# A change to a kernel

A Trainium2 kernel in Tile. Each change is traced through the code before it is run; then its result is given, and at the end why.

## The inputs

From the reference program:

~~~python
D_MODEL = 1024
BATCH = 1
SEQ = 2048
DEPTH = 1
DEC_BATCH = 8
DEC_SEQ = 16
PAST_LEN = 512
CHUNK = 64
HEAD_DIM = 64
N_FOX = 6
N_RWKV = 6
N_MEM = 4
W_FOX = N_FOX * HEAD_DIM
W_RWKV = N_RWKV * HEAD_DIM
W_MEM = N_MEM * HEAD_DIM
D_MIX = W_FOX + W_RWKV + W_MEM
N_MEM_TOK = 256
LORA_W = 32
LORA_A = 32
Q_BLOCK = 128
NORM_EPS = 1e-6
GN_EPS = 64e-5
FOX_COLS = 4 * W_FOX + N_FOX
RWKV_COLS = 4 * W_RWKV + LORA_W + LORA_A
MEM_COLS = 2 * W_MEM
N_IN = FOX_COLS + RWKV_COLS + MEM_COLS
kernel_name = "fox_rwkv7_memxattn_streaming_step"
_drawn_inputs = setup_inputs
def setup_inputs(seed: int = 0) -> dict:
    key = jax.random.key(seed)
    ks = iter(jax.random.split(key, 48))
    def nrm(shape, s=1.0):
        return s * jax.random.normal(next(ks), shape, jnp.float32)
    def gain(shape):
        return 1.0 + 0.05 * nrm(shape)
    return {
        "x_prompt": nrm((BATCH, SEQ, D_MODEL)),
        "x_sample": nrm((DEC_BATCH, DEC_SEQ, D_MODEL)),
        "mem_prompt": nrm((BATCH, N_MEM_TOK, D_MODEL)),
        "cache_fox_k": nrm((DEPTH, DEC_BATCH, PAST_LEN, N_FOX, HEAD_DIM)),
        "cache_fox_v": nrm((DEPTH, DEC_BATCH, PAST_LEN, N_FOX, HEAD_DIM)),
        "cache_fox_logf": jax.nn.log_sigmoid(2.0 + nrm((DEPTH, DEC_BATCH, PAST_LEN, N_FOX))),
        "cache_mem_k": nrm((DEPTH, DEC_BATCH, N_MEM_TOK, N_MEM, HEAD_DIM)),
        "cache_mem_v": nrm((DEPTH, DEC_BATCH, N_MEM_TOK, N_MEM, HEAD_DIM)),
        "state_rwkv": nrm((DEPTH, DEC_BATCH, N_RWKV, HEAD_DIM, HEAD_DIM), 0.3),
        "state_rwkv_shift": nrm((DEPTH, DEC_BATCH, 1, RWKV_COLS)),
        "norm_g": gain((DEPTH, D_MODEL)),
        "w_in": nrm((DEPTH, D_MODEL, N_IN), D_MODEL ** -0.5),
        "fox_q_g": gain((DEPTH, HEAD_DIM)),
        "fox_k_g": gain((DEPTH, HEAD_DIM)),
        "fox_b_f": 2.0 + 0.1 * nrm((DEPTH, N_FOX)),
        "rwkv_mu": jax.random.uniform(next(ks), (DEPTH, RWKV_COLS), jnp.float32, 0.1, 0.9),
        "rwkv_w0": -0.5 + 0.5 * nrm((DEPTH, W_RWKV)),
        "rwkv_w_up": nrm((DEPTH, LORA_W, W_RWKV), 0.3 * LORA_W ** -0.5),
        "rwkv_a0": 0.1 * nrm((DEPTH, W_RWKV)),
        "rwkv_a_up": nrm((DEPTH, LORA_A, W_RWKV), 0.5 * LORA_A ** -0.5),
        "rwkv_k_k": 0.85 + 0.05 * nrm((DEPTH, W_RWKV)),
        "rwkv_k_a": gain((DEPTH, W_RWKV)),
        "rwkv_r_k": 0.1 * nrm((DEPTH, W_RWKV)),
        "rwkv_gn_w": gain((DEPTH, W_RWKV)),
        "rwkv_gn_b": 0.01 * nrm((DEPTH, W_RWKV)),
        "mem_norm_g": gain((DEPTH, D_MODEL)),
        "w_mem_kv": nrm((DEPTH, D_MODEL, 2 * W_MEM), D_MODEL ** -0.5),
        "mem_q_g": gain((DEPTH, HEAD_DIM)),
        "mem_k_g": gain((DEPTH, HEAD_DIM)),
        "w_out": nrm((DEPTH, D_MIX, D_MODEL), D_MIX ** -0.5),
    }
def setup_inputs(seed=0):
    import zlib
    import numpy as np
    out = dict(_drawn_inputs(seed))
    spreads = {}
    factors = {'cache_fox_logf': 3.513,
     'fox_q_g': 21.475,
     'rwkv_k_k': 89.248,
     'rwkv_gn_w': 4.286,
     'rwkv_gn_b': 34.599,
     'mem_q_g': 21.369}
    for name, (base, spread) in spreads.items():
        noise = np.random.default_rng([zlib.crc32(name.encode()), seed]).standard_normal(out[name].shape)
        drawn = base * np.exp(spread * noise) if base else spread * noise
        out[name] = __import__('jax').numpy.asarray(drawn.astype(out[name].dtype))
    for name, factor in factors.items():
        out[name] = (out[name] * factor).astype(out[name].dtype)
    return out
~~~

## The kernel

This version passes the check below. Parts that the changes do not touch are left out, as marked.

~~~python
import collections
import math
from contextlib import ExitStack
import concourse.bass as bass
import concourse.tile as tile
from concourse import mybir
from concourse._compat import with_exitstack
F32 = mybir.dt.float32
F32R = mybir.dt.float32r
BF16 = mybir.dt.bfloat16
AF = mybir.ActivationFunctionType
ALU = mybir.AluOpType
AX = mybir.AxisListType
D = 1024
KC = 8
XKB = 8
VGP = 0
FIN = 1
MX = 0
OUT = 1
SAMP = ((0, 2), (1, 2), (2, 2))
# ... lines 22 to 28 stand in the diff
X0, X3, X1, X2 = 0.02, 0.35, 0.6, 0.8
CUT = ((0, 3, 5, 8), (0, 3, 5, 8), (0, 3, 5, 8), (0, 2, 4, 8))
TP = 2048
NT = 2176
NTT = 17
FQ, FK, FV, FG = 0, 384, 768, 1158
RW = 1542
LORA = RW + 1152
RG = RW + 1216
MQ, MG = 3142, 3398
EPS = 1e-6
GN_EPS = 64e-5
C0 = math.exp(-0.5)
NEG = -1.0e30
V_G, V_MG, V_MU, V_W0, V_A0, V_KK, V_KA, V_RK, V_GNW, V_GNB = 0, 8, 16, 29, 32, 35, 38, 41, 44, 47
NV = 50
@with_exitstack
def kernel_body(ctx: ExitStack, tc: tile.TileContext, I: dict, O: dict):
    nc = tc.nc
    V, S, G, PE, SY = nc.vector, nc.scalar, nc.gpsimd, nc.tensor, nc.sync
    VG = G if VGP else V
    def mm(out, lhsT, rhs, start=True, stop=True):
        PE.matmul(out, lhsT, rhs, start=start, stop=stop, skip_group_check=True)
    def tt(e, out, a, b, op):
        e.tensor_tensor(out=out, in0=a, in1=b, op=op)
    def stt(out, a, s, b, op0, op1):
        V.scalar_tensor_tensor(out=out, in0=a, scalar=s, in1=b, op0=op0, op1=op1)
    def ts(e, out, a, s1, s2, op0, op1):
        e.tensor_scalar(out=out, in0=a, scalar1=s1, scalar2=s2, op0=op0, op1=op1)
    def bc(ap, shape):
        while len(ap.shape) < len(shape):
            ap = ap.unsqueeze(len(ap.shape))
        return ap.to_broadcast(shape)
    M, A_, SUB, MAX = ALU.mult, ALU.add, ALU.subtract, ALU.max
    pools = _Pools(tc)
# ... lines 64 to 77 left out
    ident = ct("ident", [128, 128])
    SY.dma_start(ident, I["ident"])
    vec = ct("vec", [128, NV])
# ... lines 81 to 96 left out
    np_d = dt("np_d", [48, 512])
    def rsqrt_small(out, ssum, n, scale, eps):
        ts(V, out, ssum, scale, eps, M, A_)
        tt(G, out, out, mhalf[:, :n], ALU.pow)
    with ExitStack() as p1:
        c1 = pools(p1, "c1")
        def c1t(name, shape, dtype=F32):
            return c1.tile(shape, dtype, tag=name, name=name)
# ... lines 105 to 110 stand in the diff
        vh = c1t("vh", [128, 24])
        HW0, HA0, NKK, HKK, HKA, OHKA, GW5, GB5 = 0, 3, 6, 9, 12, 15, 18, 21
        for dst, src, s1, s2 in ((HW0, V_W0, 0.5, 0.0), (HA0, V_A0, 0.5, 0.0), (NKK, V_KK, -1.0, 0.0),
                                 (HKK, V_KK, 0.5, 0.0), (HKA, V_KA, 0.5, 0.0), (OHKA, V_KA, -0.5, 1.0),
                                 (GW5, V_GNW, 0.5, 0.0), (GB5, V_GNB, 0.5, 0.0)):
            ts(V, vh[:, dst:dst + 3], vec[:, src:src + 3], s1, s2, M, A_)
        WUP = c1t("WUP", [96, 2, 384], F32R)
        shp = c1t("shp", [128, 13, 8])
        SY.dma_start(shp, I["shiftT"])
        tt(V, shp, shp, bc(vec[:, V_MU:V_MU + 13], [128, 13, 8]), M)
        sho = c1t("sho", [128, 13, 9])
        carry = c1t("carry", [128, 13])
        V.memset(carry, 0.0)
        LW = c1t("LW", [96, 2, 640], F32R)
        ST = c1t("ST", [128, 3, 64])
        V.memset(ST, 0.0)
# ... lines 127 to 143 stand in the diff
        def wd_load(*parts, src="w_in"):
            where, n = [], 0
            for c0, w in parts:
                if where and where[-1][0] + where[-1][1] == c0:
                    where[-1][1] += w
                else:
                    where.append([c0, w, n])
                n += w
            key = (src, *parts)
            kept = split.get(key)
            if kept is None and src == "w_in":
# ... lines 155 to 174 left out
            out = pj.tile([128, 512], F32, tag="pj", name="pjd")
# ... lines 176 to 183 left out
        def prep_x(tok0, n, xtok, xT, gcol, tiles=None, between=lambda: None):
            nt = n // 128
# ... lines 186 to 191 left out
            for t0, t1 in ((0, 2), (2, 5)) if first else ((0, nt),):
                c0, c1 = 128 * t0, 128 * t1
                for t in range(t0, t1):
                    if first:
                        if t % 2 == 0:
                            two = rv.tile([128, 2, D], F32, tag="gm" if t < 4 else "su", name="xt", bufs=2 if t < 4 else 1)
                        xt = two[:, t % 2]
                    r0 = TP if t == 4 else tok0 + 128 * t
# ... lines 200 to 210 left out
                pb = pj.tile([128, 512], F32, tag="pj", name="pb")
# ... lines 212 to 216 left out
                for k in range(KC):
                    if not t0:
                        xk.append(tiles[k] if tiles else xs_.tile([128, 2, 640], F32R, tag="xk", name="xk", bufs=XKB))
# ... lines 220 to 226 left out
                            raw = rv.tile([128, 640], F32, tag=("bk", "bt")[k - 6], name="xraw")
# ... lines 228 to 264 left out
        def forget_cols(src, where):
# ... lines 266 to 268 left out
            pt = pj.tile([128, 512], F32, tag="pj", name="pf")
            for t in range(n // 128):
                PE.transpose(pt[:, 6 * t:6 * t + 6], sb[:, 128 * t:128 * t + 128], ident[64:70, 64:70])
            for a, m, r0 in where:
                t0, t1, nt = a // 128, r0 // 128, m // 128
                tt(V, fl[:, t1:t1 + nt, :], pt[:, 6 * t0:6 * (t0 + nt)].rearrange("p (t h) -> p t h", h=6),
                   bf_b.unsqueeze(1).to_broadcast([128, nt, 6]), A_)
        def lora_in(hl, xk, blocks, it, tok0):
            xs, xss = shifted(hl, 0, 64, 12, xk, blocks, it, "l", 6, tok0)
            for src, off, n in ((xs, 0, 512), (xss, 512, 128)):
                if src is None:
                    continue
                for j in range(2):
                    tmp = rw.tile([32, 512], F32, tag=("e1", "e3")[j], name="ltmp")[:, :n]
                    S.activation(tmp, src[32 * j:32 * j + 32, :n], AF.Identity if j else AF.Tanh)
                    hi = LW[0:32, j, off:off + n]
                    V.tensor_copy(hi, tmp)
# ... lines 286 to 297 stand in the diff
            col = lambda base: vh[:, base + p:base + p + 1]
            t_ = {}
            for nm in ("e1", "e2", "e3", "e5"):
# ... lines 301 to 306 stand in the diff
            za = ps.tile([128, 512], F32, tag="ra", name="za")
            mm(za[:, :n], WUP[:, 1, 128 * p:128 * (p + 1)], LW[:, 1, lo_:lo_ + n])
            S.activation(e3, za[:, :n], AF.Tanh, bias=col(HA0), scale=0.5)
            S.activation(e5, g, AF.Tanh, scale=0.5)
            gt = g
            stt(gt, e5, 1.0, g, A_, M)
            ts(V, e1, e1, 0.5, 0.5, M, A_)
            V.tensor_tensor_scan(e2, reset[:, 512:640] if sample else reset[:, 0:512], e1, 0.0, M, A_)
            wx = WX[0][:, :nseg * (seg + 1)].rearrange("p (s t) -> p s t", t=seg + 1)
            V.memset(wx[:, :, 0:1], 1.0)
            S.activation(wx[:, :, 1:seg + 1], seg3(e2), AF.Exp, scale=-C0)
            S.activation(iw, e2, AF.Exp, scale=C0)
# ... lines 319 to 358 stand in the diff
            S.copy(eh, e1)
            tt(G, el, e1, eh.bitcast(F32), SUB)
            mm(pbn[:, :n], bones, eh, stop=False)
            mm(pbn[:, :n], bones, el, start=False)
            bv = rv.tile([128, 512], F32, tag="bv", name="bv", bufs=2)[:, :n]
            stt(bv, pbn[:, :n], 0.5, v, M, M)
            nl = 8 * nch
            xd = rv.tile([128, 8, 32], F32, tag="xd", name="xd", bufs=2)
            G.memset(xd[:, :nch], 0.0)
            blk = lambda t, h: t[4 * nch * h:4 * nch * (h + 1), :].rearrange("(c b) (i t) -> b i c t", b=4, t=16)
            ld = dt("ld", [64, 256], bufs=2)
            for h in range(2):
                for b in range(4):
                    r0 = 64 * h + 16 * b
                    SY.dma_start(blk(ld, h)[b], gm[r0:r0 + 16, h, :nch, 16 * b:16 * b + 16])
# ... lines 374 to 376 left out
            for t in range(1, 15):
                w = tmp[:nl, :t * (15 - t)].rearrange("p (a b) -> p a b", b=15 - t)
                tt(V, w, bc(yt[:, 0:t, t:t + 1], [nl, t, 15 - t]),
                   yt[:, t:t + 1, t + 1:].to_broadcast([nl, t, 15 - t]), M)
                tt(V, yt[:, 0:t, t + 1:], yt[:, 0:t, t + 1:], w, A_)
            V.memset(yt.rearrange("p a b -> p (a b)")[:, 0:256:17], 1.0)
            ld2 = dt("ld2", [64, 256], bufs=2)
            SY.dma_start(ld2[:nl, :], yt.rearrange("p a b -> p (a b)"))
            for h in range(2):
# ... lines 386 to 393 stand in the diff
                    V.memset(xtb[64 * h:64 * h + 32, :nch, 32:64], 0.0)
            else:
                xt_ = rv.tile([128, 8, 32], F32, tag="x1", name="x1")
                g1 = rv.tile([128, 8, 32], F32, tag="g1", name="g1")
                V.transpose(xt_, xd)
                gp = pg.tile([128, 16, 32], F32, tag="gr", bufs=2, name="gw")
                for c in range(nch):
                    for q in range(4):
                        qq = slice(32 * q, 32 * q + 32)
                        mm(gp[qq, c, :], gm[qq, q // 2, c, 32 * (q % 2):32 * (q % 2) + 32], xt_[qq, c, :])
                S.copy(g1, gp[:, 0:8, :])
                for c in range(nch):
                    for q in range(4):
                        qq = slice(32 * q, 32 * q + 32)
                        mm(gp[qq, 8 + c, :], g1[qq, c, :], xd[qq, c, :])
                stt(xd[:, :, 16:32], gp[:, 8:16, 16:32], first16, xd[:, :, 16:32], M, A_)
                V.transpose(xt_, xd)
                gp = pg.tile([128, 16, 32], F32, tag="gr", bufs=2, name="gx")
                for c in range(nch):
                    for a in (0, 64):
                        mm(gp[a + 32:a + 64, c, :], gm[a:a + 32, a // 64, c, 32:64], xt_[a:a + 32, c, :])
                for a in (0, 64):
                    S.copy(g1[a + 32:a + 64], gp[a + 32:a + 64, 0:8, :])
                for c in range(nch):
                    for a in (0, 64):
                        mm(gp[a:a + 32, 8 + c, :], g1[a + 32:a + 64, c, :], xd[a + 32:a + 64, c, :])
                for a in (0, 64):
                    S.copy(xtb[a:a + 32, :, 32:64], gp[a:a + 32, 8:16, :])
# ... lines 422 to 430 stand in the diff
                        z = bk[:, c, a, :].rearrange("p (s t) -> p s t", t=16)
# ... lines 432 to 568 stand in the diff
                    pt = pg.tile([128, 512], F32, tag="gr", bufs=2, name="pst")
                    for s in range(4):
                        PE.transpose(pt[0:64, 128 * s:128 * s + 128], so[:, c, s, :], ident)
                    sst = rv.tile([64, 4, 2, 64], F32, tag="gm", name="sst", bufs=2)
                    S.copy(sst, pt[0:64, :].rearrange("p (s h k) -> p s h k", h=2, k=64))
                    for h in range(2):
                        SY.dma_start(O["rs_s"][4 * c:4 * c + 4, 2 * p + h].rearrange("s v k -> v s k"), sst[:, :, h, :])
        turned = []
        def after(*step):
# ... lines 578 to 580 left out
            if step:
                turned.append(step)
        GAIN = {"q": qg8[:, 0, :], "m": qg8[:, 1, :], "k": gains[:, 0, :], "K": gains[:, 1, :], "v": None, "V": None}
        def rows(ap, t0, nt):
# ... lines 585 to 592 left out
        def normed(o_, whats):
            nt, nh = o_.shape[1], o_.shape[2]
            sq = sm.tile([128, 8, 64], F32, tag="nsq", name="nsq", bufs=1)[:, :nt * nh]
# ... lines 596 to 607 left out
        def put(out, parts, t0):
            nt, n = out.shape[1], len(parts)
# ... lines 610 to 621 left out
        def columns(parts):
            base = {"q": FQ, "k": FK, "v": FV, "m": MQ, "K": 0, "V": 256}
# ... lines 624 to 628 left out
                out = pj.tile([128, 2, 256], F32, tag="pj", name="pjt")
# ... lines 630 to 642 left out
        def turn(sb, off, nb, part, tok0):
            pt = pj.tile([128, 512], F32, tag="pj", name="ptok")
            for t in range(nb // 128):
                PE.transpose(pt[:, 128 * t:128 * t + 128], sb[:, 128 * t:128 * t + 128], ident)
            for a, m, r0 in spans(tok0, off, nb):
                put(pt[:, a:a + m].rearrange("p (t c) -> p t c", c=128), [part], r0 // 128)
# ... lines 649 to 656 left out
        def pair(xk, blocks, tok0, *two):
            at = lambda w, c: {"f": FG, "g": MG, "m": MQ}[w] + c
            hl = wd_load(*((at(w, c), 128) for w, c in two))
            for j, (w, c) in enumerate(two):
                if w == "m":
                    narrow(hl, 128 * j, (w, c), xk, blocks, tok0)
                else:
                    gate(hl, 128 * j, (fg_d if w == "f" else mg_d)[c:c + 128], xk, blocks, tok0)
        def constants():
            for dst, a, b in ((qg8, "fox_q_g", "mem_q_g"), (gains, "fox_k_g", "mem_k_g")):
                SY.dma_start(dst[:, 0, :], I[a].partition_broadcast(128))
                SY.dma_start(dst[:, 1, :], I[b].partition_broadcast(128))
            ts(V, qg8, qg8, 0.125, None, M, ALU.bypass)
            mg, mG = (x.rearrange("p a b -> p (a b)") for x in (maskG, I["maskG"]))
            for dst, src in ((bones, I["bones"]), (mg, mG), (reset[:, 0:512], I["reset"][:, 0:512]),
                             (reset[:, 512:640], I["reset"][:, 512:640])):
# ... lines 673 to 678 stand in the diff
                raw = xs_.tile([128, 512], F32, tag="xraw", name="uraw", bufs=3)[0:32, 0:384]
                SY.dma_start(raw, I[n])
                S.copy(WUP[0:32, j, :], raw)
                S.copy(WUP[32:64, j, :], WUP[0:32, j, :].bitcast(F32))
                tt(V, WUP[64:96, j, :], raw, WUP[0:32, j, :].bitcast(F32), SUB)
        def forget():
            tri = sm.tile([128, 2, 128], F32, tag="nsq", name="tri", bufs=1)
            SY.dma_start(tri, I["tri"])
            tl = sm.tile([128, 512], F32, tag="gth", name="forget")
            lf, *w = (tl[:, 102 * j:102 * j + 102] for j in range(4))
            flf = fl.rearrange("p t h -> p (t h)")
            ts(V, w[0], flf, -1.0, None, M, ALU.bypass)
            tt(V, w[0], w[0], flf, MAX)
            S.activation(w[0], w[0], AF.Exp, scale=-1.0)
            ts(V, w[1], w[0], 1.0, 2.0, M, A_)
            V.reciprocal(w[1], w[1])
# ... lines 695 to 705 left out
            pc = ps.tile([128, 512], F32, tag="ra", name="pc")
# ... lines 707 to 717 left out
            pn = ps.tile([128, 512], F32, tag="ra", name="pn")
            PE.transpose(pn[0:96, 0:128], nck.rearrange("p h t -> p (h t)"), ident)
            nr = sm.tile([96, 128], F32, tag="w4", name="nr", bufs=1)
# ... lines 721 to 723 left out
        def memory_x():
            tiles = [rw.tile([128, 2, 256], F32R, tag=t_, name="xm") for t_ in ("e1", "e2", "e3", "e5", "xsk", "xsr")]
            tiles.append(rv.tile([128, 2, 256], F32R, tag="xsg", name="xm", bufs=2))
            tiles.append(rv.tile([128, 2, 256], F32R, tag="bv", name="xm", bufs=2))
            memx.extend(prep_x(0, 256, I["mem"], I["memT"], V_MG, tiles))
        def last_columns():
            V.memset(sho[64:128, 12, :], 0.0)
            for c0 in range(0, 13, 4):
                cn = min(4, 13 - c0)
                pt = ps.tile([128, 512], F32, tag="ra", name="psh")
# ... lines 734 to 742 left out
        def finish():
            if waiting:
                scanned.append(rwkv_scan(*rwkv_mid(*waiting.pop())))
# ... lines 746 to 748 left out
        for it in range(4):
            samp = it == 0
            tok0, n = 512 * it, 640 if samp else 512
# ... lines 752 to 759 left out
            nt, t0 = n // 128, 4 * it
# ... lines 761 to 765 left out
            for p in range(3):
# ... lines 767 to 772 left out
                waiting.append(rwkv_in(p, *(cols[x][0] for x in "krvg"), False, tok0))
                if samp:
                    scols.append([cols[x][1] for x in "krvg"])
                if (it, p) in SAMP:
# ... lines 777 to 779 left out
                    waiting.append(rwkv_in(q, *scols[q], True, TP))
# ... lines 781 to 798 left out
        pt = ps.tile([128, 512], F32, tag="ra", name="pst")
        for p in range(3):
            PE.transpose(pt[0:64, 128 * p:128 * p + 128], ST[:, p, :], ident)
        sst = rv.tile([64, 6, 64], F32, tag="gm", name="sstp", bufs=2)
        S.copy(sst, pt[0:64, 0:384].rearrange("p (h k) -> p h k", k=64))
        SY.dma_start(O["rs_p"].rearrange("h v k -> v h k"), sst)
    with ExitStack() as p2:
# ... lines 806 to 838 left out
        def split_keys(k1, k2, src, n):
            src = src[:, :n]
# ... lines 841 to 844 left out
        def turned_in(src, n):
            t_ = c2.tile([128, 4, 128], F32, tag="tok", name="tok", bufs=3)[:, :n // 128]
            SY.dma_start(t_, src.rearrange("(t p) c -> p t c", p=128))
            pt = qa.tile([128, 512], F32, tag="pt", bufs=PTB, name="pt")
# ... lines 849 to 860 left out
        def fox_keys(U, hp):
            cs = slice(128 * hp, 128 * hp + 128)
            U["K1"], U["K2"], U["vt"] = [], [], []
            def block(g0):
# ... lines 865 to 867 left out
                pt = turned_in(k_d[gs, cs], 512)
# ... lines 869 to 879 left out
        def mem_keys(U, hp):
            cs = slice(128 * hp, 128 * hp + 128)
            def step():
                m = big("Km", F32R)
                U["vt"] = [values_in(m[:, 1024:1540], mv_d[:, cs], 2)]
                pt = turned_in(mk_d[:, cs], 256)
# ... lines 886 to 891 left out
        def queries(U, q, qsrc, qb, hp, fox):
            s_ = "" if fox else "m"
            def load():
                pt = turned_in(qsrc, 512)
# ... lines 896 to 902 left out
                for h in range(2):
                    src = pt[64 * h:64 * h + 64]
# ... lines 905 to 908 left out
            def fox_max(h, t, c0, nk):
                n = min(512, nk - c0)
                pm = qb_.tile([128, 512], F32, tag="pm", name="pm", bufs=PMB)
# ... lines 912 to 920 left out
                pm = qb_.tile([128, 512], F32, tag="pm", name="pm", bufs=PMB)
# ... lines 922 to 932 left out
                pr = qa.tile([128, 512], F32, tag="pt", bufs=PTB, name="pr")
# ... lines 934 to 957 left out
                pS = qc.tile([128, 512], F32, tag="pS", name="pS", bufs=PSB)
# ... lines 959 to 1018 left out
                R["gt"] = lt.tile([128, 512], F32, tag="gt", name="gt", bufs=1)
# ... lines 1020 to 1045 left out
                pt = qa.tile([128, 512], F32, tag="pt", bufs=PTB, name="pt3")
# ... lines 1047 to 1067 left out
                pS = qb_.tile([128, 512], F32, tag="pm", name="pS3", bufs=PMB)
# ... lines 1069 to 1075 left out
                    pN = qb_.tile([128, 512], F32, tag="pm", name="pN3", bufs=PMB)
# ... lines 1077 to 1090 left out
            def turn(h):
                PT = R["PT"] = R["D"][:, 1280:1920].rearrange("p (a b) -> p a b", b=128)
                for g0 in range(0, nall // 128, 4):
                    gn = min(4, nall // 128 - g0)
                    pt = qa.tile([128, 512], F32, tag="pt", bufs=PTB, name="pt3b")
                    for t in range(gn):
                        PE.transpose(pt[:, 128 * t:128 * t + 128], R["sb"][:, 128 * (g0 + t):128 * (g0 + t) + 128], ident)
                    S.copy(PT[:, g0:g0 + gn, :], pt[:, :128 * gn].rearrange("p (a b) -> p a b", b=128))
            def values(h):
                rr = slice(64 * h, 64 * h + 64)
                po = qa.tile([128, 512], F32, tag="pt", bufs=PTB, name="po3")
# ... lines 1102 to 1148 left out
                py = qa.tile([128, 512], F32, tag="pt", bufs=PTB, name="py")
# ... lines 1150 to 1179 left out
                py = qa.tile([128, 512], F32, tag="pt", bufs=PTB, name="py")
# ... lines 1181 to 1222 left out
        at, mix = 0, []
        def spread(steps, a, b, kind):
            mix.extend((a + (b - a) * (i + .5) / len(steps), kind, i, f) for i, f in enumerate(steps))
# ... lines 1226 to 1228 left out
        for j, (_, main, nend) in enumerate(units):
# ... lines 1230 to 1257 left out
_WEIGHTS = (0.0, 0.15, 0.3, 0.45)
_STAY = (0, 2500)
_LOOSE = ("pt", "pj")
# ... lines 1261 to 1263 left out
    def __call__(self, ctx, name, bufs=1, space=None):
        pool = ctx.enter_context(self.tc.tile_pool(name=name, bufs=bufs, **({"space": space} if space else {})))
# ... lines 1266 to 1272 left out
    for _, k in dims[1:]:
# ... lines 1274 to 1278 left out
        at = [off]
        for st, k in dims:
# ... lines 1281 to 1317 left out
        space = lambda a: str(getattr(a.tensor, "_space", ""))
# ... lines 1319 to 1375 left out
    history, deps, tiles, tile = {}, [], [], {}
    for k, i in enumerate(ins):
        use, dep = _touched(i), {}
# ... lines 1379 to 1397 left out
    ins, eng, cost, deps, tiles, tile = prog
# ... lines 1399 to 1432 left out
    for p, (space, below) in pools.below.items():
# ... lines 1434 to 1440 left out
        self.shape, self.free, self.base, self.last, self.turned, self.cells = None, {}, 0, -1e9, -1e9, {}
# ... lines 1442 to 1454 left out
        s, _ = self.starts(c, ready)
# ... lines 1456 to 1469 left out
def _schedule(prog, runs, over, weight, stay, loose=(), rank=None):
    ins, eng, cost, deps, tiles, tile = prog
    nodes, node = runs
    count = len(nodes)
    of = [eng[m[0]] for m in nodes]
    before = [sorted({node[j] for k in m for j in deps[k]} - {x}) for x, m in enumerate(nodes)]
# ... lines 1476 to 1493 left out
    after = [sorted({q for n in used[x] for q in over.get(pool[n], ())}) for x in range(count)]
    pooled, below, at, own = {}, [0] * count, 0, [0] * count
# ... lines 1496 to 1518 left out
    array, held = _Array(), {"DVE": [], "Pool": []}
    ready, end, done, start = [0] * count, [0] * count, [False] * count, [0] * count
    released, alive, wire, base, order = {}, set(), 0, 0, []
# ... lines 1522 to 1540 left out
    while len(order) < count:
# ... lines 1542 to 1563 left out
        _, _, x, e, s, r = best
# ... lines 1565 to 1583 left out
        else:
            wait = 0
            if e == "DVE" and c.shares:
                wait = max([b - s for a, b, z in held["Pool"][-4:] if a < s < b and (c.two or z.reads)], default=0)
            elif e == "Pool":
                wait = max([b - s for a, b, z in held["DVE"][-4:] if a < s < b and (z.two or c.reads)], default=0)
            free[e], end[x] = s + wait + c.own, s + wait + c.time
            if e == "Pool" or c.shares and e == "DVE":
                held[e].append((s + wait, free[e], c))
# ... lines 1593 to 1609 left out
    over, runs = _overlaps(pools, prog[-1]), _visits(prog)
    _, _, start = min((_schedule(prog, runs, over, w, stay, _LOOSE) for w in _WEIGHTS for stay in _STAY),
                      key=lambda x: x[0])
    at = {}
# ... lines 1614 to 1623 left out
    nc.cur_bb.bb.instructions = out + sorted(part, key=lambda x: at[x.name])
# ... lines 1625 to 1674 left out
    it, tt = np.meshgrid(i % 64, i % 64, indexing="ij")
    causal = np.where(i[None, :] < 64, it < tt, it <= tt)
    same = it // 16 == tt // 16
# ... lines 1678 to 1708 left out
~~~

## The check

Each version is built for the chip and then run in the instruction-level simulator with its race detector on. The run must end, and the outputs must be finite and agree with the reference within bounds. A version can fail by a data race, a semaphore race, a deadlock, NaN or inf, wrong values, a read of memory that it has not written, or a refusal by the build. The simulator fills memory that was never written with NaN and refuses most reads of bytes that still belong to an earlier tile. Tile gives a tile its slot at its first write; tiles of one tag take their slots in the order in which the code first writes them, while other ready work may be reordered; a deadlock over slots is found when the kernel is built.

## Change 1, to the kernel above

~~~diff
--- before.py
+++ after.py
@@ -22,7 +22,7 @@
 PMB, PSB, PB, HB, LB, LAG, NKB, BIG, POB, PTB = 2, 2, 2, 5, 5, 3, 4, 7, 1, 3
 PL = "G"
 FILL = 0
-WRAW, WHL = 2, 5
+WRAW, WHL = 2, 4
 PART = 0.8
 XW = -1
 XH = 0.98
@@ -105,6 +105,7 @@
         maskG = c1t("maskG", [128, 2, 128], BF16)
         reset = c1t("reset", [128, 640], BF16)
         bones = c1t("bones", [128, 128], F32R)
+        centre = c1t("centre", [128, 128])
         seqm = c1t("seqm", [128, 4])
         omu = c1t("omu", [128, 13])
         ts(V, omu, vec[:, V_MU:V_MU + 13], -1.0, 1.0, M, A_)
@@ -127,17 +128,17 @@
         AR0 = [c1t(f"AR0_{j}", [128, 2, 512]) for j in range(2)]
         WX = [c1t(f"WX_{j}", [128, 8 * 65]) for j in range(1)]
         XT = [c1t(f"XT_{j}", [128, 8, 64]) for j in range(2)]
-        sv = [c1t(f"sv_{j}", [128, 2, 8]) for j in range(2)]
         for j in range(2):
-            V.memset(sv[j], 1.0)
             G.memset(XT[j], 0.0)
+        AD = c1t("AD", [128, 8, 128])
+        G.memset(AD, 0.0)
         first16 = c1t("first16", [128, 1])
         rv = pools(p1, "rv")
         sm = pools(p1, "sm", bufs=2)
         rw = pools(p1, "rw")
         xs_ = pools(p1, "xs")
         ws = pools(p1, "ws", bufs=WHL)
-        pj = pools(p1, "pj", bufs=4, space=bass.MemoryType.PSUM)
+        pj = pools(p1, "pj", bufs=3, space=bass.MemoryType.PSUM)
         pg = pools(p1, "pg", bufs=2, space=bass.MemoryType.PSUM)
         ps = pools(p1, "ps", space=bass.MemoryType.PSUM)
         split = {}
@@ -286,12 +287,29 @@
                     V.tensor_copy(LW[64:96, j, off:off + n], hi.bitcast(F32))
                     tt(V, LW[32:64, j, off:off + n], tmp, hi.bitcast(F32), SUB)
         state = {"n": 0}
-        blocks8 = [(h, i, j) for h in range(2) for i in range(2) for j in range(2)]
+        quarters = [(0, 0), (1, 1), (0, 1), (1, 0)]
+        def at(h, a=0):
+            return slice(64 * (h ^ a), 64 * (h ^ a) + 64)
+        def per_head(sq, nt):
+            pss = ps.tile([128, 512], F32, tag="ra", name="pss")
+            for t in range(nt):
+                for j in range(2):
+                    mm(pss[64 * j:64 * j + 64, 2 * t:2 * t + 2], sq[:, 128 * t + 64 * j:128 * t + 64 * j + 64],
+                       bones[:, 0:128:64].bitcast(F32))
+            r = sm.tile([128, 8], F32, tag="inv", name="inv")[:, :2 * nt]
+            V.tensor_copy(r, pss[:, :2 * nt])
+            return r
+        def spread(r, nt, pool, tag):
+            out = pool.tile([128, 512], F32, tag=tag, name="spr")
+            for t in range(nt):
+                for h in range(2):
+                    mm(out[at(h), 128 * t:128 * t + 128], r[:, 2 * t + h:2 * t + h + 1].to_broadcast([128, 64]), ident)
+            return out[:, :128 * nt]
         def rwkv_in(p, k, r, v, g, sample, tok0):
             n, seg, nseg, nch = (128, 16, 8, 2) if sample else (512, 64, 8, 8)
             j = state["n"] % 2
             state["n"] += 1
-            ar, xtb, svt = AR0[j], XT[j], sv[j]
+            ar, xtb, nt = AR0[j], XT[j], n // 128
             lo_ = 512 if sample else 0
             seg3 = lambda ap: ap.rearrange("p (s t) -> p s t", t=seg)
             ch3 = lambda ap: ap.rearrange("p (c t) -> p c t", t=64)
@@ -301,6 +319,10 @@
                 t_[nm] = rw.tile([128, 512], F32, tag=nm, name=nm)[:, :n]
             e1, e2, e3, e5 = (t_[x] for x in ("e1", "e2", "e3", "e5"))
             iw = e2
+            S.activation(ar[:, 1, :n], k, AF.Square, scale=vec[:, V_KK + p:V_KK + p + 1])
+            inv = per_head(ar[:, 1, :n], nt)
+            V.tensor_scalar_max(inv, inv, 1e-24)
+            V.reciprocal(inv, inv)
             zw = ps.tile([128, 512], F32, tag="ra", name="zw")
             mm(zw[:, :n], WUP[:, 0, 128 * p:128 * (p + 1)], LW[:, 0, lo_:lo_ + n])
             S.activation(e1, zw[:, :n], AF.Tanh, bias=col(HW0), scale=0.5)
@@ -319,40 +341,26 @@
             wc = sm.tile([128, 8], F32, tag="wc", name="wc")
             V.tensor_copy(wc, wx[:, :, seg])
             stt(seg3(ar[:, 0, :n]), seg3(k), col(NKK), wx[:, :, 0:seg], M, M)
+            tt(V, ar[:, 0, :n], ar[:, 0, :n], spread(inv, nt, ps, "ra"), M)
             tt(V, seg3(ar[:, 1, :n]), seg3(r), wx[:, :, 1:seg + 1], M)
             ts(G, e5, e3, col(HKA), col(OHKA), M, A_)
             tt(G, e5, k, e5, M)
             stt(e3, e3, 1.0, iw, A_, M)
             bk = rv.tile([128, 8, 2, 64], F32, tag="bk", name="bk")
-            for h in range(2):
-                rr = slice(64 * h, 64 * h + 64)
-                stt(bk[rr, :nch, h, :], ch3(k[rr]), vh[rr, HKK + p:HKK + p + 1], ch3(e3[rr]), M, M)
-            for h in range(2):
-                rr = slice(64 * h, 64 * h + 64)
-                tt(V, bk[rr, :nch, 1 - h, :], ch3(e5[rr]), ch3(iw[rr]), M)
+            stt(bk[:, :nch, 0, :], ch3(k), vh[:, HKK + p:HKK + p + 1], ch3(e3), M, M)
+            tt(V, bk[:, :nch, 1, :], ch3(e5), ch3(iw), M)
             tt(G, e1, r, e5, M)
             S.activation(e1, e1, AF.Identity, scale=vec[:, V_RK + p:V_RK + p + 1])
-            S.activation(e3, k, AF.Square, scale=vec[:, V_KK + p:V_KK + p + 1])
-            pss = ps.tile([128, 512], F32, tag="ra", name="pss")
-            for c in range(nch):
-                mm(pss[0:64, 2 * c:2 * c + 2], e3[:, 64 * c:64 * c + 64], bones[:, 0:128:64].bitcast(F32))
-            for h in range(2):
-                rr = slice(64 * h, 64 * h + 64)
-                V.tensor_scalar_max(svt[rr, h, :nch], pss[0:64, h:2 * nch:2], 1e-24)
-                V.reciprocal(svt[rr, h, :nch], svt[rr, h, :nch])
             gm = rv.tile([128, 2, 8, 128], F32, tag="gm", name="gm", bufs=2)
             for c0 in range(0, nch, 4):
                 cn = min(4, nch - c0)
                 gp = [pg.tile([128, 4, 128], F32, tag="gr", bufs=2, name=f"gr{h}") for h in range(2)]
                 for c in range(c0, c0 + cn):
-                    for h in range(2):
-                        rr = slice(64 * h, 64 * h + 64)
-                        mm(gp[h][:, c - c0, :], bk[rr, c, :, :].rearrange("p a b -> p (a b)"),
-                           ar[rr, :, 64 * c:64 * c + 64])
-                for c in range(c0, c0 + cn):
-                    for h in range(2):
-                        stt(gm[:, h, c, :], gp[h][:, c - c0, :], svt[:, h, c:c + 1], maskG[:, 1 if sample else 0, :],
-                            M, M)
+                    for h, a in quarters:
+                        mm(gp[h][at(h, a), c - c0, :], bk[at(h), c, a, :], ar[at(h), :, 64 * c:64 * c + 64])
+                for h in range(2):
+                    tt(V, gm[:, h, c0:c0 + cn, :], gp[h][:, :cn, :],
+                       maskG[:, 1 if sample else 0, :].unsqueeze(1).to_broadcast([128, cn, 128]), M)
             pbn = ps.tile([128, 512], F32, tag="ra", name="pbn")
             eh = rw.tile([128, 512], F32R, tag="e2", name="eh")[:, :n]
             el = rw.tile([128, 512], F32R, tag="e3", name="el")[:, :n]
@@ -386,8 +394,8 @@
                 for b in range(4):
                     r0 = 64 * h + 16 * b
                     SY.dma_start(xd[r0:r0 + 16, :nch, 16 * (b % 2):16 * (b % 2) + 16], blk(ld2, h)[b])
-            return p, sample, n, nch, tok0, ar, xtb, xd, gm, wc, gt, bv, bk, svt, v
-        def rwkv_mid(p, sample, n, nch, tok0, ar, xtb, xd, gm, wc, gt, bv, bk, svt, v):
+            return p, sample, n, nch, tok0, ar, xtb, xd, gm, wc, gt, bv, bk, v
+        def rwkv_mid(p, sample, n, nch, tok0, ar, xtb, xd, gm, wc, gt, bv, bk, v):
             ch3 = lambda ap: ap.rearrange("p (c t) -> p c t", t=64)
             if sample:
                 for h in range(2):
@@ -422,9 +430,9 @@
             for q in range(4):
                 qq = slice(32 * q, 32 * q + 32)
                 S.copy(xtb[qq, :nch, 32 * (q % 2):32 * (q % 2) + 32], xd[qq, :nch, :])
-            for h in range(2):
-                rr = slice(64 * h, 64 * h + 64)
-                V.tensor_copy(gm[rr, h, :nch, 0:64], ch3(ar[rr, 0, :n]))
+            if sample:
+                for h in range(2):
+                    V.tensor_copy(gm[at(h), h, :nch, 0:64], ch3(ar[at(h), 0, :n]))
             for a in range(2):
                 if sample:
                     for c in range(nch):
@@ -432,137 +440,140 @@
                         tt(G, z, z, bc(wc[:, 4 * c:4 * c + 4], [128, 4, 16]), M)
                 else:
                     tt(G, bk[:, :, a, :], bk[:, :, a, :], bc(wc, [128, 8, 64]), M)
-            bt = rv.tile([128, 8, 2, 64], F32, tag="bt", name="bt")
+            bt = rv.tile([128, 2, 8, 64], F32, tag="bt", name="bt")
+            two = rv.tile([128, 2, 1024], F32, tag="su", name="su")
             if sample:
-                sS = rv.tile([128, 2176], F32, tag="su", name="sS")
-                y1 = sS[:, 2048:2176].rearrange("p (c v) -> p c v", v=64)
-                um_so, sS = (sS[:, 1024 * j:1024 * j + 1024].rearrange("p (c h s v) -> p c h s v", c=2, h=2, s=4)
-                             for j in (1, 0))
-                sU = rv.tile([128, 2, 2, 64], F32, tag="x1", name="sU")
+                sS, um_so = (two[:, j].rearrange("p (c h s v) -> p c h s v", c=2, h=2, s=4) for j in range(2))
+                uv = rv.tile([128, 2, 2, 64], F32, tag="x1", name="sU")
                 for h in range(2):
                     for c in range(2):
                         SY.dma_start(sS[64 * h:64 * h + 64, c, h, :, :],
                                      I["stateT"][4 * c:4 * c + 4, 2 * p + h].rearrange("s k v -> k s v"))
             else:
-                su = rv.tile([128, 9, 2, 2, 64], F32, tag="su", name="su")
-            for c0 in range(0, nch, 4):
-                cn = min(4, nch - c0)
-                pt = pg.tile([128, 512], F32, tag="gr", bufs=2, name="pbt")
-                for c in range(cn):
-                    PE.transpose(pt[:, 128 * c:128 * c + 128], bk[:, c0 + c, :, :].rearrange("p a b -> p (a b)"), ident)
-                tt(V, bt[:, c0:c0 + cn], pt[:, :128 * cn].rearrange("p (c h d) -> p c h d", h=2, d=64),
-                   bc(svt[:, :, c0:c0 + cn].rearrange("p h c -> p c h"), [128, cn, 2, 64]), M)
-            v3 = ch3(v)
-            for h, i, j in blocks8:
-                r0 = 64 - 64 * h + 32 * j
-                dst = (sU[:, :, h] if sample else su[:, 0:8, h, 0])[r0:r0 + 32, :, 32 * i:32 * i + 32]
-                V.transpose(dst, v3[64 * h + 32 * i:64 * h + 32 * i + 32, :, 32 * j:32 * j + 32])
+                uv = two[:, 0].rearrange("p (h c v) -> p h c v", h=2, v=64)
+                zr = two[:, 1].rearrange("p (c a v) -> p c a v", a=2, v=64)
+            turn = lambda to, src, h: mm(to, src, ident[at(h), at(h)])
+            pv = pg.tile([128, 8, 64], F32, tag="gr", bufs=2, name="pvt")
+            if not sample:
+                pa = pg.tile([128, 8, 64], F32, tag="gr", bufs=2, name="pat")
+            for c in range(nch):
+                for h in range(2):
+                    turn(pv[at(h, 1), c, :], v[at(h), 64 * c:64 * c + 64], h)
+                    if not sample:
+                        turn(pa[at(h), c, :], ar[at(h), 0, 64 * c:64 * c + 64], h)
             for h in range(2):
-                rr = slice(64 - 64 * h, 128 - 64 * h)
+                S.copy(uv[at(h, 1), h], pv[at(h, 1), :nch])
                 if sample:
-                    S.copy(sS[rr, :, h, :, :], sU[rr, :, h, :].unsqueeze(2).to_broadcast([64, 2, 4, 64]))
-                else:
-                    S.copy(su[rr, 0:8, h, 1, :], su[rr, 0:8, h, 0, :])
+                    S.copy(sS[at(h, 1), :, h], uv[at(h, 1), h].unsqueeze(2).to_broadcast([64, 2, 4, 64]))
+            if not sample:
+                S.copy(zr[:, :, 0, :], pa)
+                pm = pg.tile([128, 8, 64], F32, tag="gr", bufs=2, name="pmv")
+                for c in range(nch):
+                    for h in range(2):
+                        mm(pm[at(h), c, :], gm[at(h, 1), h, c, 0:64], uv[at(h, 1), h, c, :])
+                V.tensor_copy(zr[:, :, 1, :], pm)
+            pt = [pg.tile([128, 8, 64], F32, tag="gr", bufs=2, name="pbt") for _ in range(2)]
+            for c in range(nch):
+                for h, a in quarters:
+                    turn(pt[h][at(h, a), c, :], bk[at(h), c, a, :], h)
+            for h in range(2):
+                S.copy(bt[:, h, :nch], pt[h][:, :nch])
             if sample:
-                return p, sample, n, nch, tok0, ar, xtb, gm, bt, wc, gt, bv, (sS, sU, um_so, y1)
-            return p, sample, n, nch, tok0, ar, xtb, gm, bt, wc, gt, bv, su
+                return p, sample, n, nch, tok0, ar, xtb, gm, bt, wc, gt, bv, (sS, uv, um_so)
+            return p, sample, n, nch, tok0, ar, xtb, gm, bt, wc, gt, bv, (uv, zr)
         def rwkv_scan(p, sample, n, nch, tok0, ar, xtb, gm, bt, wc, gt, bv, su):
-            col = lambda base: vh[:, base + p:base + p + 1]
-            ns = 4 if sample else 1
+            ch3 = lambda ap: ap.rearrange("p (c t) -> p c t", t=64)
             if sample:
-                sS, sU, um_so, y1 = su
-            else:
-                for h in range(2):
-                    rr = slice(64 * h, 64 * h + 64)
-                    V.tensor_copy(su[rr, 0, h, 0, :], ST[rr, p, :])
-            if sample:
+                sS, uv, um_so = su
                 um, so = um_so[:, 0], um_so[:, 1]
-                m4 = lambda: seqm.unsqueeze(2).to_broadcast([128, 4, 64])
-                def pick(dst, src):
+                py = ps.tile([128, 8, 64], F32, tag="sc", bufs=2, name="sy")
+                m4 = seqm.unsqueeze(2).to_broadcast([128, 4, 64])
+                for c in range(nch):
+                    sc = ps.tile([128, 8, 64], F32, tag="sc", bufs=2, name="sc")
+                    pp_, pS = (sc[:, a:a + 4, :].rearrange("p a b -> p (a b)") for a in (0, 4))
+                    for h in range(2):
+                        mm(pp_[at(h)], gm[:, h, c, 0:64], sS[:, c, h])
+                    pb = sm.tile([128, 64], F32, tag="pb", name="pb_")
                     w = sm.tile([128, 4, 64], F32, tag="w4", name="w4", bufs=1)
-                    tt(V, w, src, m4(), M)
-                    V.tensor_reduce(out=dst, in_=w.rearrange("p s v -> p v s"), op=A_, axis=AX.X)
-            ys = [y1] if sample else []
-            for c in range(nch):
-                if sample or c % 4 == 0:
-                    sc = ps.tile([128, 8, 64], F32, tag="sc", name="sc")
-                pp_, pS = sc[:, 0:4, :].rearrange("p a b -> p (a b)"), (sc[:, 4:8, :] if sample else sc[:, 2:4, :]).rearrange("p a b -> p (a b)")
-                py = sc[:, 1 if sample else 4 + c % 4, :]
-                for h in range(2):
-                    rr = slice(64 * h, 64 * h + 64)
-                    mm(pp_[rr, :64 * ns], gm[:, h, c, 0:64],
-                       sS[:, c, h, :, :] if sample else su[:, c, h, 0, :])
-                pb = sm.tile([128, 64], F32, tag="pb", name="pb_")
-                if sample:
-                    pick(pb, pp_[:, :256].rearrange("p (s v) -> p s v", v=64))
-                else:
-                    V.tensor_copy(pb, pp_[:, :64])
-                for h in range(2):
-                    rr = slice(64 * h, 64 * h + 64)
-                    pu = sc[:, 0 if sample else 1, :]
-                    mm(pu[rr, :64], xtb[rr, c, :], pb[rr])
-                    (V.tensor_copy if h else S.copy)(sU[rr, c, h, :] if sample else su[rr, c, h, 1, :], pu[rr, :64])
-                uv = (lambda h: sU[:, c, h, :]) if sample else (lambda h: su[:, c, h, 1, :])
-                if sample:
+                    tt(V, w, pp_.rearrange("p (s v) -> p s v", v=64), m4, M)
+                    V.tensor_reduce(out=pb, in_=w.rearrange("p s v -> p v s"), op=A_, axis=AX.X)
+                    pu = sc[:, 0, :]
                     for h in range(2):
-                        tt(V, um[:, h], sU[:, c, h, :].unsqueeze(1).to_broadcast([128, 4, 64]), m4(), M)
-                for h in range(2):
-                    rr = slice(64 * h, 64 * h + 64)
-                    mm(pS[rr, :64 * ns], bt[:, c, h, :], um[:, h] if sample else uv(h))
-                for h in range(2):
-                    rr = slice(64 * h, 64 * h + 64)
-                    if sample:
+                        mm(pu[at(h)], xtb[at(h), c, :], pb[at(h)])
+                    for h in range(2):
+                        (V.tensor_copy if h else S.copy)(uv[at(h), h, c, :], pu[at(h)])
+                    for h in range(2):
+                        tt(V, um[:, h], uv[:, h, c, :].unsqueeze(1).to_broadcast([128, 4, 64]), m4, M)
+                    for h in range(2):
+                        mm(pS[at(h)], bt[:, h, c, :], um[:, h])
+                    for h in range(2):
+                        rr = at(h)
                         w = sm.tile([128, 4, 64], F32, tag="w4", name="w4b", bufs=1)
                         tt(V, w[rr], sS[rr, c, h, :, :], bc(wc[rr, 4 * c:4 * c + 4], [64, 4, 64]), M)
-                        tt(V, so[rr, c], w[rr], pS[rr, :256].rearrange("p (s v) -> p s v", v=64), A_)
-                    else:
-                        dst = ST[rr, p, :] if c == nch - 1 else su[rr, c + 1, h, 0, :]
-                        stt(dst, su[rr, c, h, 0, :], wc[rr, c:c + 1], pS[rr, :64], M, A_)
-                if sample:
-                    p1_ = pg.tile([128, 512], F32, tag="gr", bufs=2, name="pY1")
+                        tt(V, so[rr, c], w[rr], pS[rr].rearrange("p (s v) -> p s v", v=64), A_)
                     for h in range(2):
-                        rr = slice(64 * h, 64 * h + 64)
-                        mm(p1_[rr, :256], ar[rr, 1, 64 * c:64 * c + 64], sS[rr, c, h, :, :])
-                    pick(y1[:, c, :], p1_[:, :256].rearrange("p (s v) -> p s v", v=64))
+                        mm(py[at(h), c, :], uv[:, h, c, :], gm[:, h, c, 64:128])
+                    for h in range(2):
+                        for s in range(4):
+                            mm(py[at(h), c, 16 * s:16 * s + 16], sS[at(h), c, h, s, :],
+                               ar[at(h), 1, 64 * c + 16 * s:64 * c + 16 * s + 16], start=False)
+                return p, sample, n, nch, tok0, gt, bv, py, so
+            uv, zr = su
+            za = rv.tile([128, 8, 64], F32, tag="za", name="za")
+            for c0 in range(0, 8, 4):
+                pz = pg.tile([128, 4, 2, 64], F32, tag="gr", bufs=2, name="pz")
+                for c in range(4):
+                    for h in range(2):
+                        mm(pz[at(h), c], xtb[at(h), c0 + c, :], zr[at(h), c0 + c])
+                S.copy(za[:, c0:c0 + 4], pz[:, :, 0, :])
+                for h in range(2):
+                    (V.tensor_copy if h else S.copy)(uv[at(h), h, c0:c0 + 4], pz[at(h), :, 1, :])
+            ya = rv.tile([128, 8, 64], F32, tag="ya", name="ya")
+            for a in range(2):
+                pz = pg.tile([128, 8, 64], F32, tag="gr", bufs=2, name="pa")
+                for c in range(8):
+                    for h in range(2):
+                        mm(pz[at(h), c, :], za[at(h), c, :], gm[at(h), h, c, 64:128] if a else bt[at(h), h, c, :])
+                if a:
+                    tt(V, ya, pz, ch3(ar[:, 1, :n]), A_)
                 else:
                     for h in range(2):
-                        rr = slice(64 * h, 64 * h + 64)
-                        mm(py[rr], ar[rr, 1, 64 * c:64 * c + 64], su[rr, c, h, 0, :], stop=False)
+                        S.copy(AD[at(h), :, at(h)], pz[at(h)])
+            pS = ps.tile([128, 8, 64], F32, tag="sc", bufs=2, name="sc")
+            for c in range(8):
                 for h in range(2):
-                    mm(py[64 * h:64 * h + 64], gm[:, h, c, 64:128], uv(h), start=sample)
-                if sample:
-                    tt(V, y1[:, c, :], y1[:, c, :], py, A_)
-                elif c % 4 == 3:
-                    ysb = sm.tile([128, 4, 64], F32, tag="ysb", name="ysb")
-                    S.copy(ysb, sc[:, 4:8, :])
-                    ys.append(ysb)
-            for c0 in range(0, nch, 4):
-                cn = min(4, nch - c0)
-                ysb = ys[c0 // 4]
-                st = sm.tile([128, 2, 4], F32, tag="st", name="st")[:, :, :cn]
-                V.tensor_reduce(out=st[:, 0, :], in_=ysb, op=A_, axis=AX.X)
-                ts(V, st[:, 0, :], st[:, 0, :], 1.0 / 64, None, M, ALU.bypass)
-                tt(V, ysb, ysb, bc(st[:, 0, :], [128, cn, 64]), SUB)
-                ysq = sm.tile([128, 4, 64], F32, tag="w4", name="ysq", bufs=1)[:, :cn]
-                S.activation(ysq, ysb, AF.Square)
-                V.tensor_reduce(out=st[:, 1, :], in_=ysq, op=A_, axis=AX.X)
-                rsqrt_small(st[:, 1, :], st[:, 1, :], cn, 1.0 / 64, GN_EPS)
-                tt(V, ysb, ysb, bc(st[:, 1, :], [128, cn, 64]), M)
-                ys[c0 // 4] = ysb
-            if sample:
-                return p, sample, n, nch, tok0, gt, bv, ys, so
-            return p, sample, n, nch, tok0, gt, bv, ys, None
-        def rwkv_out(p, sample, n, nch, tok0, gt, bv, ys, so):
-            col = lambda base: vh[:, base + p:base + p + 1]
-            yd = rv.tile([128, 512], F32, tag="bt", name="yd")[:, :n].rearrange("p (c t) -> p c t", t=64)
-            for c0 in range(0, nch, 4):
-                cn = min(4, nch - c0)
-                for h, i, j in blocks8:
-                    V.transpose(yd[64 * h + 32 * j:64 * h + 32 * j + 32, c0:c0 + cn, 32 * i:32 * i + 32],
-                                ys[c0 // 4][64 * h + 32 * i:64 * h + 32 * i + 32, :, 32 * j:32 * j + 32])
-            yd = yd.rearrange("p c t -> p (c t)")
-            stt(bv, yd, col(GW5), bv, M, A_)
-            stt(bv, bv, col(GB5), gt, A_, M)
+                    mm(pS[at(h), c, :], bt[:, h, c, :], uv[:, h, c, :], start=c == 0)
+            py = ps.tile([128, 8, 64], F32, tag="sc", bufs=2, name="sy")
+            for c in range(8):
+                for h in range(2):
+                    mm(py[at(h), c, :], uv[:, h, c, :], gm[:, h, c, 64:128], start=c == 0)
+            st = rv.tile([128, 8, 64], F32, tag="st", name="st")
+            cur, states = ST[:, p, :], []
+            for c in range(8):
+                states.append(cur)
+                mm(pS[:, c, :], AD[:, c, :], cur, start=False)
+                dst = st[:, c, :]
+                stt(dst, cur, wc[:, c:c + 1], pS[:, c, :], M, A_)
+                cur = dst
+            for c in range(8):
+                for h in range(2):
+                    mm(py[at(h), c, :], states[c][at(h)], ya[at(h), c, :], start=False)
+            G.tensor_copy(ST[:, p, :], cur)
+            return p, sample, n, nch, tok0, gt, bv, py, None
+        def rwkv_out(p, sample, n, nch, tok0, gt, bv, py, so):
+            nt = n // 128
+            two = rv.tile([128, 2, 512], F32, tag="bt", name="yd")
+            ysb, sq = two[:, 0, :n], two[:, 1, :n]
+            S.copy(ysb, py.rearrange("p c t -> p (c t)")[:, :n])
+            yc = pg.tile([128, 512], F32, tag="gr", bufs=2, name="yc")[:, :n]
+            mm(yc, centre, ysb)
+            S.activation(sq, yc, AF.Square)
+            S.copy(ysb, yc)
+            r = per_head(sq, nt)
+            rsqrt_small(r, r, 2 * nt, 1.0 / 64, GN_EPS)
+            stt(ysb, ysb, vh[:, GW5 + p:GW5 + p + 1], spread(r, nt, ps, "ra"), M, M)
+            stt(bv, bv, vh[:, GB5 + p:GB5 + p + 1], ysb, A_, A_)
+            tt(V, bv, bv, gt, M)
             SY.dma_start(o_d[384 + 128 * p:384 + 128 * (p + 1), tok0:tok0 + n], bv)
             if sample:
                 for c in range(2):
@@ -673,6 +684,7 @@
                 raw = xs_.tile([128, 512], F32, tag="xraw", name="craw", bufs=3)[:, :src.shape[1]]
                 SY.dma_start(raw, src)
                 S.copy(dst, raw)
+            stt(centre, bones.bitcast(F32), -1.0 / 64, ident, M, A_)
             SY.dma_start(seqm, I["seqm"])
             SY.dma_start(first16, I["first16"])
             for j, n in enumerate(("w_up", "a_up")):
~~~

### Trace

**1. Hunks in order.**
- `WHL` 5 to 4: pool `ws` loses a slot.
- New c1 tile `centre` [128,128].
- `sv` removed. `AD` [128,8,128] added, zeroed on G. `pj` bufs 4 to 3.
- New helpers `quarters`, `at`, `per_head` (tags `ra`, `inv`), `spread` (tag `ra`). `nt` added.
- `rwkv_in` head: Square into `ar[:,1]`, `per_head`, max, reciprocal.
- `rwkv_in` body: `ar[:,0]` scaled by `spread(inv)`, `bk` laid out by `a`, Gram matmuls by quarters, mask by `tt`.
- `svt` leaves the tuples.
- `rwkv_mid`: `gm` copy for samples only, `bt` [128,2,8,64], `su` [128,2,1024], PE turns into tag `gr`.
- `rwkv_scan`: tag `sc` bufs=2, new tiles `za`, `ya`, `st`, new accumulation flags.
- `rwkv_out`: `centre` matmul, `per_head`, `spread`.
- `constants`: writes `centre`.

**2. PSUM space.** Banks: `pj` 3, `gr` 2, `ra` 1, `sc` 2, total 8. The passing version had 4+2+1+1 = 8. Every new PSUM tile holds 512 fp32, one bank. It fits.

**3. SBUF growth per partition.** Added: `centre` 512 B, `AD` 4096, `za`, `ya`, `st` 6144, 10752 B in all. Removed: `su` falls from 9·256·4 = 9216 to 8192, tag `ysb` 2×1024, and one `ws` slot whose shape is in left-out lines. The total cannot be formed.

**4. `per_head`: is the output shape and placement right?** With t=0, j=1, the stationary operand is `sq[:, 64:128]` (K=128, M=64), the moving one is `bones[:, 0:128:64]` [128,2], and the output is `pss[64:128, 0:2]`. So partition 64j+i holds token 128t+64j+i and column 2t+h holds head h. The last trip, t=3, writes columns 6:8. Each matmul is a single start group, and a start clears bits, not data. The copy reads `pss[:, :2*nt]`, all written. The Square scratch in `ar[:,1]` is later overwritten by `seg3(r)*wx`, a dependency that Tile tracks on the tile.

**5. `spread`.** The stationary operand is `r[:, 2t+h]` broadcast to [128,64], with free step 0, against `ident`. This gives out[m,n] = r[n, 2t+h], which is the head's value for token 128t+n on partitions `at(h)`. The Trainium skill, "TensorE: Matmul & The Clock Gate", gives a column step range of -1,023 to 1,024 for fast weight load, which contains 0, but that path excludes fp32; for an fp32 step of 0 the Trainium skill does not say. The consumers `tt(V, ar, ar, spread, M)` and the `stt` in `rwkv_out` each take one PSUM input.

**6. Is moving `inv` onto a alone equivalent?** The old code scaled the b rows of `gm` and `bt` by 1/|kk|² of token i. The new code scales a by 1/|kk|² of its own token. The update is S·a_t·b_tᵀ with both vectors from the same token, so the product is unchanged. The chunk matrix changes by a diagonal similarity.

**7. Tag `ra`, one slot.** In `rwkv_in` the order is `pss`, `zw`, `za`, `spr`, `pbn`. In `rwkv_out` it is `pss`, then `spr`. Each is read out before the next is needed, and `spr` depends on `inv` in SBUF only. No cycle forms.

**8. Gram quarters: do row tiles share a bank?** For h=0, `gp[0][0:64]` takes `bk[0:64,c,0]` and `gp[0][64:128]` takes `bk[0:64,c,1]`. For h=1, b lands at `at(1,0)` = 64:128 and k at 0:64, the same layout as the old `bk[rr,:,1-h]`. Bank h is written only from rows `at(h)`. `maskG` therefore still fits.

**9. Turns in `rwkv_mid`.** `pv` is written from rows 0:64 into partitions 64:128, and from rows 64:128 into 0:64. The Trainium skill, "PSUM — Partial Sum Buffer", measures the collision of two row tiles for one bank × quadrant. These pairs use disjoint quadrants, as do `pa`, `pm` and `pz`.
- Tag `gr` with two slots: `pv` and `pa` are live together. `pm` needs `pv` or `pa` released, and its matmuls wait on the `uv` copies anyway.
- `pt[0]` follows `pa`, and `pt[1]` follows `pm`, whose reader `V.tensor_copy(zr[:, :, 1, :], pm)` needs no `pt`.
- `pm` reads `gm[at(h,1), h, c, 0:64]`, the k·a rows, which are intact.

**10. Unwritten reads of `uv`?** The v half `uv[at(h,1), h]` is written in mid. The u half `uv[at(h), h, c0:c0+4]` is written from `pz` for c0=0 and 4, before the K=128 reads `uv[:, h, c, :]`. For samples, `sS[at(h)]` comes from the DMA and `sS[at(h,1)]` from the copy. `AD` off-diagonal blocks come from the memset, and the diagonal blocks are rewritten each call. `centre` is written in `constants`; its call site is left out.

**11. Prompt accumulation in `pS`.** At c=0, start clears the bank for quadrants `at(0)`, then `at(1)`. For c=1..7 the bits are clear, so each write overwrites and sets. All columns are then set. `mm(pS[:, c, :], AD[:, c, :], cur, start=False)` adds. Each `stt` read is ordered against the next matmul by Tile's same-bank tracking. Math: AD[k',k] = Σ_t za[t,k']·bt[t,k], so out[k,v] = Σ AD[k',k]·S[k',v], as required.

**12. Prompt `py`.** It uses the same `start=c == 0` idiom with K=128, then K=64 adds. The h=0 add uses rows 0:64 into partitions 0:64, and h=1 uses rows 64:128 into 64:128, so the two row tiles are in disjoint quadrants. The full-array matmuls precede them in program order, in which the same PSUM page says matmuls start and complete. `ya` = r + zaᵀ·G(b,r) has layout [k,t], matching `ch3(ar[:,1])`. `ST` is written by G from SBUF `st[:,7]`, after the reads of `states[0]`.

**13. Sample `py`: does the start at c=1 hurt c=0?** The c=0 adds are traced before the c=1 start matmuls and are finished groups; only bits are cleared. For c=1, columns 64:128 are written and set, then four 16-column adds follow. This holds in trace order. The kernel's own `_schedule` reorders instructions, and its dependency lines are left out. The passing code already relied on flags with `stop=False` then `start=sample`, but under different neighbours, so this stays a residual risk. `pu` overwrites `sc[:,0]` after `pb` is formed, and `pS` starts on columns 256:512.

**14. Tag `sc`, two slots: deadlock?** A sample writes `sc`(0), `sy`, `sc`(1). `sc`(1) takes the slot of `sc`(0), whose readers `so[...]` need nothing later. `py` lives until `S.copy(ysb, py...)` in `rwkv_out`. If the next scan is traced first, its `pS` uses the free slot and its `py` waits for that copy or for its own `pS` to be released. The copy needs a `bt` slot, tag `yd`, while the next `bt` is read by that scan's earlier `pS` matmuls and, for a sample, by c=1. The old `yd` also held tag `bt` with one slot, and `ysb` had two slots. The call order of `rwkv_out` against `finish` is left out, so no cycle can be shown from the printed lines.

**15. `rwkv_out` math.** `centre` = I − bones/64 removes the head mean over partitions. The variance is Σyc²/64 + eps via `rsqrt_small` with G pow on SBUF. The result is (bv + GB5 + yc·GW5·r)·gt, equal to the old two-step form. `yc` is read by ScalarE only. For the sample, only `py[:, :128]`, which is written, is read.

**16. Fewer `ws` and `pj` slots.** The lines that hold these tiles live are left out.

**17. Weighing.** No printed line gives a certain fault. The possible ones are SBUF space (step 3), a slot cycle (14, 16), the step-0 stationary operand (5) and reordering around start flags (13). The riskiest new access is the shared-bank accumulation in `pS` and `py`, closed by `start=c == 0`. The forecast is a pass.

Verdict before the run: it passes the check (chance of passing: 62 in 100).

### Result

The version passed the check. It also gave the right result on a Trainium2 chip.

## Why change 1 passed

A near version failed with a data race:

~~~text
PsumBankConflict: PSUM bank conflict (core 0): PE WRITE(pbt_1532) and the earlier PE WRITE(pbt_1532) both use PSUM bank 3, partitions 0-31, and nothing orders them: the earlier instruction is PE instruction #878 and engine PE is only synchronized with PE instructions through #856. PSUM collision: two Tensor Engine matmuls from different row tiles (stationary operands at SBUF partitions 0 and 64, tiling mode 64x64) write the same PSUM bank quadrant (partitions 0-63 and 0-63) without ordering. The PE array runs different row tiles of one tiling mode concurrently; on trn2 this is NRT error 1004 (PSUM_COLLISION) at 4 or more fp32 columns per matmul and silently wrong sums at 1-2 columns.
[cut]
~~~

From that version to this one (the hunks that bear on the fault; 4 others are left out):

~~~diff
--- before.py
+++ after.py
@@ -437,5 +441,5 @@
                 else:
                     tt(G, bk[:, :, a, :], bk[:, :, a, :], bc(wc, [128, 8, 64]), M)
-            bt = rv.tile([128, 8, 2, 64], F32, tag="bt", name="bt")
+            bt = rv.tile([128, 2, 8, 64], F32, tag="bt", name="bt")
             two = rv.tile([128, 2, 1024], F32, tag="su", name="su")
             if sample:
@@ -464,16 +473,10 @@
                         mm(pm[at(h), c, :], gm[at(h, 1), h, c, 0:64], uv[at(h, 1), h, c, :])
                 V.tensor_copy(zr[:, :, 1, :], pm)
-                pa = pg.tile([128, 8, 64], F32, tag="gr", bufs=2, name="pat")
-                for c in range(nch):
-                    for h in range(2):
-                        turn(pa[at(h), c, :], ar[at(h), 0, 64 * c:64 * c + 64], h)
-                S.copy(zr[:, :, 0, :], pa)
-            for c0 in range(0, nch, 4):
-                cn = min(4, nch - c0)
-                pt = pg.tile([128, 4, 2, 64], F32, tag="gr", bufs=2, name="pbt")
-                for c in range(cn):
-                    for h, a in quarters:
-                        turn(pt[at(h, a), c, h, :], bk[at(h), c0 + c, a, :], h)
-                S.copy(bt[:, c0:c0 + cn], pt[:, :cn])
+            pt = [pg.tile([128, 8, 64], F32, tag="gr", bufs=2, name="pbt") for _ in range(2)]
+            for c in range(nch):
+                for h, a in quarters:
+                    turn(pt[h][at(h, a), c, :], bk[at(h), c, a, :], h)
+            for h in range(2):
+                S.copy(bt[:, h, :nch], pt[h][:, :nch])
             if sample:
                 return p, sample, n, nch, tok0, ar, xtb, gm, bt, wc, gt, bv, (sS, uv, um_so)
@@ -503,5 +506,5 @@
                         tt(V, um[:, h], uv[:, h, c, :].unsqueeze(1).to_broadcast([128, 4, 64]), m4, M)
                     for h in range(2):
-                        mm(pS[at(h)], bt[:, c, h, :], um[:, h])
+                        mm(pS[at(h)], bt[:, h, c, :], um[:, h])
                     for h in range(2):
                         rr = at(h)
@@ -526,32 +529,35 @@
                 for h in range(2):
                     (V.tensor_copy if h else S.copy)(uv[at(h), h, c0:c0 + 4], pz[at(h), :, 1, :])
-            tr = rv.tile([128, 2, 8, 64], F32, tag="tr", name="tr")
+            ya = rv.tile([128, 8, 64], F32, tag="ya", name="ya")
             for a in range(2):
                 pz = pg.tile([128, 8, 64], F32, tag="gr", bufs=2, name="pa")
                 for c in range(8):
                     for h in range(2):
-                        mm(pz[at(h), c, :], za[at(h), c, :], gm[at(h), h, c, 64:128] if a else bt[at(h), c, h, :])
+                        mm(pz[at(h), c, :], za[at(h), c, :], gm[at(h), h, c, 64:128] if a else bt[at(h), h, c, :])
                 if a:
-                    tt(V, tr[:, 1], pz, ch3(ar[:, 1, :n]), A_)
+                    tt(V, ya, pz, ch3(ar[:, 1, :n]), A_)
                 else:
-                    S.copy(tr[:, 0], pz)
+                    for h in range(2):
+                        S.copy(AD[at(h), :, at(h)], pz[at(h)])
             pS = ps.tile([128, 8, 64], F32, tag="sc", bufs=2, name="sc")
             for c in range(8):
                 for h in range(2):
-                    mm(pS[at(h), c, :], bt[:, c, h, :], uv[:, h, c, :])
+                    mm(pS[at(h), c, :], bt[:, h, c, :], uv[:, h, c, :], start=c == 0)
             py = ps.tile([128, 8, 64], F32, tag="sc", bufs=2, name="sy")
             for c in range(8):
                 for h in range(2):
-                    mm(py[at(h), c, :], uv[:, h, c, :], gm[:, h, c, 64:128])
-            st = rv.tile([128, 7, 64], F32, tag="st", name="st")
-            cur = ST[:, p, :]
+                    mm(py[at(h), c, :], uv[:, h, c, :], gm[:, h, c, 64:128], start=c == 0)
+            st = rv.tile([128, 8, 64], F32, tag="st", name="st")
+            cur, states = ST[:, p, :], []
+            for c in range(8):
+                states.append(cur)
+                mm(pS[:, c, :], AD[:, c, :], cur, start=False)
+                dst = st[:, c, :]
+                stt(dst, cur, wc[:, c:c + 1], pS[:, c, :], M, A_)
+                cur = dst
             for c in range(8):
                 for h in range(2):
-                    mm(pS[at(h), c, :], tr[at(h), 0, c, :], cur[at(h)], start=False)
-                for h in range(2):
-                    mm(py[at(h), c, :], cur[at(h)], tr[at(h), 1, c, :], start=False)
-                dst = st[:, c, :] if c < 7 else ST[:, p, :]
-                stt(dst, cur, wc[:, c:c + 1], pS[:, c, :], M, A_)
-                cur = dst
+                    mm(py[at(h), c, :], states[c][at(h)], ya[at(h), c, :], start=False)
+            G.tensor_copy(ST[:, p, :], cur)
             return p, sample, n, nch, tok0, gt, bv, py, None
         def rwkv_out(p, sample, n, nch, tok0, gt, bv, py, so):
~~~

The weakest place was the turn of `bk` into `bt`, where K=64 matmuls from SBUF partitions 0 and 64 write PSUM. The near version had one tile, `pt[at(h, a), c, h, :]`. Over `quarters`, (0,0) uses rows 0:64 and writes partitions 0:64. (1,1) uses rows 64:128 and writes `at(1, 1)`, also 0:64, in the same bank. That matches the message: tile `pbt_1532`, operands at partitions 0 and 64, outputs "0-63 and 0-63". The two columns differ, but that does not help.

The rule comes from the Trainium skill, "PSUM — Partial Sum Buffer", and the message agrees: two row tiles of one tiling mode writing one bank × quadrant with nothing ordering them raise error 1004 at 4 or more fp32 columns. These matmuls write 64.

This version has `pt = [pg.tile(...) for _ in range(2)]` and `turn(pt[h][at(h, a), c, :], ...)`, so bank h is written only from rows `at(h)`. `gp[h]` follows the same pattern. `pv`, `pa`, `pm` and `pz` share a bank across row tiles but write disjoint partition halves.

The prompt accumulations in `pS` and `py` hold through `start=c == 0`: one clear per bank × quadrant, then every column set before the `start=False` adds. The near version started every chunk, so chunks 0 to 6 would likely lose their first term (the message shown reports only the race).

The trace in hindsight. The forecast was right. Steps 8, 9, 11 and 12 hold on what they tested: row tiles in separate banks or on disjoint quadrants, and `start=c == 0`. No step that bears on the result is demonstrably false, but two hold slips. Step 3 leaves the `inv` tiles of `per_head` out of its additions and the `sv` tiles and the old `sm` tag `st` out of its removals, so its lists are incomplete. Step 14 calls `yd` a tag, where the code has `tag="bt", name="yd"`.

The trace left a gap. Step 9 tested `pt[0]` and `pt[1]` only for slots, never for row tiles sharing a bank, which is the place where the near version failed; step 8 made that test for `gp[h]` alone.

Steps 3, 13, 14 and 16 and the call site in step 10 rested on left-out lines. The build settles SBUF space and slot cycles. The correct chip result settles, for that run, the step-0 stationary operand of step 5 and the start-flag ordering of step 13.

To carry over. When a change adds matmuls whose operands start at SBUF partitions 0 and 64, list for every PSUM tile which row tile writes which partitions. Two row tiles of one tiling mode must not meet unordered in one bank × quadrant, even on different columns.
